# Mixer block with gated recurrence, linear attention, memory attention and output projection

A Trainium2 kernel in Tile, and a series of changes to it. Each change is traced through the code, then its result is given.

The kernel normalises prompt, sample and memory rows, transposes them into `hh` and `hl`, and runs every large matmul as three products of high and low F32R parts. Weight tiles stream through the two-slot tags `raw`, `hi` and `lo`: `wprep` splits one tile while `wload` fetches up to two ahead. Branches b, a and c run as Python generators that `slot` advances between groups of matmuls, so ScalarE, VectorE and GpSimd work is placed among TensorE work. `down` projects the products, gates them with `sz` tiles and accumulates in `merged`, and `wout_prep` then overwrites `hh` and `hl` with `w_out`. Tile orders the data accesses and gives out slots, and `tc.manual_schedule()` is entered for the whole body.

## The inputs

The reference program's inputs, by name, type and shape:

~~~text
x_prompt: float32 [1, 1024, 1024]
x_sample: float32 [1, 32, 1024]
mem_prompt: float32 [1, 256, 1024]
cache_mem_k: float32 [1, 1, 256, 4, 128]
cache_mem_v: float32 [1, 1, 256, 4, 128]
state_hgrn: float32 [1, 1, 4, 128, 128]
state_conv: float32 [1, 1, 3, 1024]
state_lru: float32 [1, 1, 1024]
g_mix: float32 [1, 1024]
w_in: float32 [1, 1024, 8192]
lb_logits: float32 [2, 512]
g_a_out: float32 [1, 512]
w_a_down: float32 [1, 512, 1024]
w_conv: float32 [1, 4, 1024]
b_conv: float32 [1, 1024]
w_lru_r: float32 [1, 16, 64, 64]
b_lru_r: float32 [1, 1024]
w_lru_i: float32 [1, 16, 64, 64]
b_lru_i: float32 [1, 1024]
lru_lambda: float32 [1, 1024]
w_b_down: float32 [1, 1024, 1024]
g_mem: float32 [1, 1024]
w_mem_k: float32 [1, 1024, 512]
w_mem_v: float32 [1, 1024, 512]
w_c_down: float32 [1, 512, 1024]
w_out: float32 [1, 1024, 1024]
g_final: float32 [1024]
~~~

## The kernel

This version passes the check below.

~~~python
from contextlib import ExitStack
import concourse.bass as bass
import concourse.tile as tile
from concourse import mybir
from concourse._compat import with_exitstack
F32 = mybir.dt.float32
F32R = mybir.dt.float32r
U32 = mybir.dt.uint32
AF = mybir.ActivationFunctionType
OP = mybir.AluOpType
AX = mybir.AxisListType
PS = bass.MemoryType.PSUM
D = 1024
NSMP = 32
GN = (384, 384, 288)
EPS = 1e-6
V_BCONV, V_BR, V_BI, V_LAM, V_WC, V_SC, V_SL, V_LB, V_GA = 0, 8, 16, 24, 32, 64, 88, 96, 104
NV = 108
C_QA, C_FA, C_VA, C_GA, C_XB, C_GB, C_QC, C_GC, C_ZA, C_ZB, C_ZC = (
    0, 512, 1024, 1536, 2048, 3072, 4096, 4608, 5120, 6144, 7168)
T_BUFS, T2_BUFS = 45, 24
@with_exitstack
def kernel_body(ctx: ExitStack, tc: tile.TileContext, I, O):
    nc = tc.nc
    const = ctx.enter_context(tc.tile_pool(name="const", bufs=1))
    hpool = ctx.enter_context(tc.tile_pool(name="hT", bufs=1))
    wpool = ctx.enter_context(tc.tile_pool(name="w", bufs=2))
    kvp = ctx.enter_context(tc.tile_pool(name="kv", bufs=6))
    small = ctx.enter_context(tc.tile_pool(name="small", bufs=6))
    dense = ctx.enter_context(tc.tile_pool(name="dense", bufs=3, space=PS))
    aux = ctx.enter_context(tc.tile_pool(name="aux", bufs=5, space=PS))
    ctx.enter_context(tc.manual_schedule())
    def copy_r(out, in_):
        nc.scalar.activation(out, in_, AF.Copy)
    def sub_r(out, a, hi, eng=None):
        (eng or nc.vector).tensor_tensor(out, a, hi.bitcast(F32), op=OP.subtract)
    def split(hi, lo, x, eng=None):
        copy_r(hi, x)
        sub_r(lo, x, hi, eng)
    def mms(ps, pairs):
        n = len(pairs)
        out = []
        for i, (ah, al, bh, bl) in enumerate(pairs):
            out.append((ps, ah, bh, i == 0, False))
            out.append((ps, ah, bl, False, False))
            out.append((ps, al, bh, False, i == n - 1))
        return out
    def issue(ms):
        for ps, a, b, st, sp in ms:
            nc.tensor.matmul(ps, a, b, start=st, stop=sp)
    def mm3(ps, pairs):
        issue(mms(ps, pairs))
    def abank(name):
        return aux.tile([128, 512], F32, tag="a", name=name)
    def dbank(name):
        return dense.tile([128, 512], F32, tag="d", name=name)
    slow, fast = [], []
    def advance(lst):
        for g in list(lst):
            try:
                next(g)
            except StopIteration:
                lst.remove(g)
    def start(gen, quick=False):
        (fast if quick else slow).append(gen)
    def slot(ms, after=None):
        if len(ms) > 12:
            h = len(ms) // 2
            issue(ms[:h])
            advance(fast)
            issue(ms[h:])
        else:
            issue(ms)
        advance(fast)
        advance(slow)
        if after is not None:
            after()
    loaded, prepped = {}, {}
    wtiles = []
    def wload(n):
        if n >= len(wtiles) or n in loaded:
            return
        src, r0, kt, c0 = wtiles[n]
        raw = wpool.tile([128, 8, 128], F32, tag="raw", name="wraw")
        nc.sync.dma_start(raw[:, :kt, :], src[r0:r0 + kt * 128, c0:c0 + 128].rearrange("(k p) c -> p k c", p=128))
        loaded[n] = raw
    def wprep(n, eng=None):
        if n >= len(wtiles) or n in prepped:
            return
        wload(n)
        raw = loaded.pop(n)
        kt = wtiles[n][2]
        hi = wpool.tile([128, 8, 128], F32R, tag="hi", name="whi")
        lo = wpool.tile([128, 8, 128], F32R, tag="lo", name="wlo")
        split(hi[:, :kt, :], lo[:, :kt, :], raw[:, :kt, :], eng)
        loaded[n] = None
        prepped[n] = (hi, lo)
        wload(n + 1)
        wload(n + 2)
    wcur = [0]
    def wtile(slots, eng=None):
        n = wcur[0]
        wcur[0] += 1
        wprep(n, eng)
        w = prepped[n]
        for i, (mk, after) in enumerate(slots):
            def then(i=i, after=after):
                if i == 0:
                    wprep(n + 1, eng)
                if after is not None:
                    after()
            slot(mk(w), then)
    ident = const.tile([128, 128], F32, name="ident")
    neghalf = const.tile([128, 1], F32, name="neghalf")
    nc.gpsimd.memset(neghalf, -0.5)
    nc.gpsimd.memset(ident, 1.0)
    nc.gpsimd.affine_select(ident, ident, pattern=[[1, 128]], compare_op=OP.is_equal, fill=0.0,
                            base=0, channel_multiplier=-1)
    def rsqrt(ss, n, scale):
        v = small.tile([128, 1], F32, tag="rsv", name="rsv")
        r = small.tile([128, 1], F32, tag="rsr", name="rsr")
        nc.gpsimd.tensor_scalar(v[:n], ss[:n], scale, EPS, op0=OP.mult, op1=OP.add)
        nc.gpsimd.tensor_tensor(r[:n], v[:n], neghalf[:n], op=OP.pow)
        return r
    w_in = I["w_in"][0]
    for wname in ("w_mem_k", "w_mem_v"):
        for j in range(4):
            wtiles.append((I[wname][0], 0, 8, j * 128))
    def plan_b(i):
        wtiles.append((w_in, 0, 8, C_XB + i * 128))
        wtiles.append((w_in, 0, 8, C_GB + i * 128))
    def plan_down(src, r0, zoff, ahead):
        if zoff is not None:
            for it in range(ahead):
                wtiles.append((w_in, 0, 8, zoff + it * 128))
        for it in range(8):
            if zoff is not None and it + ahead < 8:
                wtiles.append((w_in, 0, 8, zoff + (it + ahead) * 128))
            wtiles.append((src, r0, 4, it * 128))
    AH_B, AH_A, AH_C = 3, 3, 3
    for i in range(5):
        plan_b(i)
    plan_down(I["w_b_down"][0], 0, None, 0)
    for i in range(5, 8):
        plan_b(i)
    plan_down(I["w_b_down"][0], 512, C_ZB, AH_B)
    for j in range(4):
        for c in (C_FA, C_VA, C_QA, C_GA):
            wtiles.append((w_in, 0, 8, c + j * 128))
    plan_down(I["w_a_down"][0], 0, C_ZA, AH_A)
    for j in range(4):
        for c in (C_GC, C_QC):
            wtiles.append((w_in, 0, 8, c + j * 128))
    plan_down(I["w_c_down"][0], 0, C_ZC, AH_C)
    hh = [hpool.tile([128, 8, GN[g]], F32R, name=f"hh{g}") for g in range(3)]
    hl = [hpool.tile([128, 8, GN[g]], F32R, name=f"hl{g}") for g in range(3)]
    kvt = [kvp.tile([128, 3, 128], F32, tag="t", name=f"kvt{i}") for i in range(6)]
    def kv(u):
        return kvt[u // 3][:, u % 3, :]
    VT = const.tile([128, NV], F32, name="VT")
    sneg = const.tile([128, 8], F32, name="sneg")
    spos = const.tile([128, 8], F32, name="spos")
    lb = const.tile([128, 4], F32, name="lb")
    oml = const.tile([128, 4], F32, name="oml")
    def vcol(i):
        return VT[:, i:i + 1]
    with tc.tile_pool(name="ph0", bufs=3, reuse_waits="tile") as ph0:
        def bcast(src, name):
            t = ph0.tile([128, D], F32, tag=name, bufs=1, name=name)
            nc.sync.dma_start(t, bass.AP(tensor=src.tensor, offset=src.offset, ap=[[0, 128], [1, D]]))
            return t
        gts = {}
        xsrc = [I["x_prompt"][0, t * 128:(t + 1) * 128, :] for t in range(8)] + [I["x_sample"][0]]
        jobs = [(I["mem_prompt"][0, t * 128:(t + 1) * 128, :], 128, "gm", hh[2], hl[2], t * 128) for t in range(2)]
        jobs += [(xsrc[t], 128 if t < 8 else NSMP, "gx", hh[t // 3], hl[t // 3], (t % 3) * 128) for t in range(9)]
        xts, hts, rss, pts = {}, {}, {}, {}
        def n_load(s):
            src, n = jobs[s][0], jobs[s][1]
            xts[s] = ph0.tile([128, D], F32, tag="xt", name="xt")
            nc.sync.dma_start(xts[s][:n], src)
        def n_sq(s):
            n = jobs[s][1]
            ht = hts[s] = ph0.tile([128, D], F32, tag="ht", name="ht")
            ss = small.tile([128, 1], F32, tag="ss", name="ss")
            nc.scalar.activation(ht[:n], xts[s][:n], AF.Square, scale=1.0 / 32.0, accum_out=ss[:n])
            rss[s] = rsqrt(ss, n, 1.0)
        def n_mul(s):
            n = jobs[s][1]
            nc.vector.scalar_tensor_tensor(hts[s][:n], xts[s][:n], rss[s][:n], gts[jobs[s][2]][:n],
                                           op0=OP.mult, op1=OP.mult)
        def n_tr(s):
            n = jobs[s][1]
            pts[s] = []
            for q in range(2):
                pt = abank("pt").rearrange("p (k c) -> p k c", c=128)
                for kk in range(4):
                    k = q * 4 + kk
                    nc.tensor.transpose(pt[:, kk, :n], hts[s][:n, k * 128:(k + 1) * 128], ident[:n, :n])
                pts[s].append(pt)
        def n_out(s):
            _, n, _, dh, dl, off = jobs[s]
            for q in range(2):
                pt = pts[s][q]
                a, b = dh[:, q * 4:q * 4 + 4, off:off + n], dl[:, q * 4:q * 4 + 4, off:off + n]
                copy_r(a, pt[:, :, :n])
                sub_r(b, pt[:, :, :n], a)
        warm = ph0.tile([128, 1], F32, bufs=1, name="warm")
        nc.scalar.activation(warm, neghalf, AF.Square)
        n_load(0)
        gts["gm"] = bcast(I["g_mem"], "gm")
        n_load(1)
        wload(0)
        n_load(2)
        gts["gx"] = bcast(I["g_mix"], "gx")
        wload(1)
        nj = len(jobs)
        def norm_step(s):
            if s < nj:
                n_sq(s)
            if 0 <= s - 1 < nj:
                n_mul(s - 1)
                n_tr(s - 1)
            if 2 <= s + 2 < nj and s >= 1:
                n_load(s + 2)
            if 0 <= s - 2 < nj:
                n_out(s - 2)
        vt = ph0.tile([NV, 128], F32, bufs=1, name="vt")
        def load_vecs():
            for r, s in ((V_BCONV, I["b_conv"][0]), (V_BR, I["b_lru_r"][0]), (V_BI, I["b_lru_i"][0]),
                         (V_LAM, I["lru_lambda"][0]), (V_SL, I["state_lru"][0, 0]), (V_GA, I["g_a_out"][0])):
                nc.sync.dma_start(vt[r:r + s.shape[0] // 128, :], s.rearrange("(r c) -> r c", c=128))
            nc.sync.dma_start(vt[V_WC:V_WC + 32, :], I["w_conv"][0].rearrange("j (r c) -> (j r) c", c=128))
            nc.sync.dma_start(vt[V_SC:V_SC + 24, :], I["state_conv"][0, 0].rearrange("j (r c) -> (j r) c", c=128))
            nc.sync.dma_start(vt[V_LB:V_LB + 8, :], I["lb_logits"].rearrange("j (r c) -> (j r) c", c=128))
        def vec_consts():
            pt = abank("ptvec")
            nc.tensor.transpose(pt[:, :NV], vt, ident[:NV, :NV])
            nc.vector.tensor_copy(VT, pt[:, :NV])
            yield
            lam = VT[:, V_LAM:V_LAM + 8]
            ab, e, q, q2, acc, mx = (ph0.tile([128, 8], F32, bufs=1, name=f"tq{i}") for i in range(6))
            l0, l1 = VT[:, V_LB:V_LB + 4], VT[:, V_LB + 4:V_LB + 8]
            t0, t1, m4 = (ph0.tile([128, 4], F32, bufs=1, name=f"tl{i}") for i in range(3))
            nc.vector.tensor_scalar(ab, lam, -1.0, None, op0=OP.mult)
            nc.vector.tensor_scalar(mx, ab, 0.0, None, op0=OP.max)
            nc.vector.tensor_tensor(ab, ab, lam, op=OP.max)
            nc.vector.tensor_tensor(m4, l0, l1, op=OP.max)
            nc.vector.tensor_tensor(t0, l0, m4, op=OP.subtract)
            nc.vector.tensor_tensor(t1, l1, m4, op=OP.subtract)
            yield
            nc.scalar.activation(e, ab, AF.Exp, scale=-1.0)
            nc.scalar.activation(t0, t0, AF.Exp)
            nc.scalar.activation(t1, t1, AF.Exp)
            yield
            nc.vector.tensor_tensor(t1, t0, t1, op=OP.add)
            nc.vector.reciprocal(t1, t1)
            nc.vector.tensor_tensor(lb, t0, t1, op=OP.mult)
            nc.vector.tensor_scalar(oml, lb, -1.0, 1.0, op0=OP.mult, op1=OP.add)
            nc.vector.tensor_scalar(q, e, 2.0, None, op0=OP.add)
            nc.vector.reciprocal(q, q)
            nc.vector.tensor_tensor(q, q, e, op=OP.mult)
            nc.vector.tensor_tensor(q2, q, q, op=OP.mult)
            nc.vector.memset(acc, 1.0 / 15.0)
            for c in (13, 11, 9, 7, 5, 3, 1):
                nc.vector.tensor_tensor(acc, acc, q2, op=OP.mult)
                nc.vector.tensor_scalar(acc, acc, 1.0 / c, None, op0=OP.add)
            nc.vector.tensor_tensor(acc, acc, q, op=OP.mult)
            nc.vector.scalar_tensor_tensor(acc, acc, 2.0, mx, op0=OP.mult, op1=OP.add)
            nc.vector.tensor_scalar(spos, acc, 8.0, None, op0=OP.mult)
            nc.vector.tensor_scalar(sneg, acc, -8.0, None, op0=OP.mult)
        def mem_evac(which, j, ps):
            cm = ph0.tile([128, 2, 128], F32, tag="cm", name="cm")
            nc.scalar.activation(cm, ps[:, :256].rearrange("p (a b) -> p a b", b=128), AF.Copy)
            yield
            pt = abank("ptm").rearrange("p (k c) -> p k c", c=128)
            for h in range(2):
                nc.tensor.transpose(pt[:, h, :], cm[:, h, :], ident)
            om = ph0.tile([128, 2, 128], F32, tag="om", name="om")
            nc.vector.tensor_copy(om, pt[:, 0:2, :])
            for h in range(2):
                nc.gpsimd.tensor_copy(kv(j * 4 + which * 2 + h), (cm if which == 0 else om)[:, h, :])
            yield
            nc.sync.dma_start(O[5 + which][0, 0, :, j, :].rearrange("(a p) d -> p a d", p=128), om)
        for s in range(4):
            norm_step(s)
        wprep(0)
        load_vecs()
        def feed():
            for s in range(4, 10):
                norm_step(s)
                yield
        start(feed())
        for n in range(8):
            which, j = divmod(n, 4)
            ps = dbank("psmem")
            def mk(w, ps=ps):
                return mms(ps[:, :256], [(w[0][:, k, :], w[1][:, k, :], hh[2][:, k, :256], hl[2][:, k, :256])
                                         for k in range(8)])
            if n == 3:
                start(vec_consts())
            wtile([(mk, lambda which=which, j=j, ps=ps: start(mem_evac(which, j, ps)))],
                  nc.gpsimd if n % 2 else None)
        pre = {}
        w = prepped[wcur[0]]
        for g in range(2):
            ps = pre[g] = dbank("psxb")[:, :GN[g]]
            mm3(ps, [(w[0][:, k, :], w[1][:, k, :], hh[g][:, k, :], hl[g][:, k, :]) for k in range(8)])
            if g == 0:
                norm_step(10)
                advance(slow)
        norm_step(11)
        norm_step(12)
        while slow:
            advance(slow)
    tp = ctx.enter_context(tc.tile_pool(name="t", bufs=1, reuse_waits="tile"))
    phase = ExitStack()
    def next_phase(name, bufs):
        phase.close()
        return phase.enter_context(tc.tile_pool(name=name, bufs=bufs, reuse_waits="tile"))
    def T(g, name, dt=F32):
        if g < 2:
            return tp.tile([128, 384], dt, tag="t", bufs=T_BUFS, name=name)
        return tp.tile([128, 288], dt, tag="t2", bufs=T2_BUFS, name=name)
    def inproj_slots(name, out, after=None):
        r = []
        for g in range(3):
            def mk(w, g=g):
                if g in pre:
                    out[name, g] = pre.pop(g)
                    return []
                ps = dbank(name)[:, :GN[g]]
                out[name, g] = ps
                return mms(ps, [(w[0][:, k, :], w[1][:, k, :], hh[g][:, k, :], hl[g][:, k, :]) for k in range(8)])
            r.append((mk, (lambda g=g: after(g)) if after else None))
        return r
    def prod_split(x, g):
        ph, pl = T(g, "ph", F32R), T(g, "pl", F32R)
        split(ph, pl, x)
        return ph, pl
    bp = next_phase("bp", 1)
    ST = const.tile([128, 64], F32, name="ST")
    stv = ST.rearrange("p (r i) -> p i r", i=8)
    scv = VT[:, V_SC:V_SC + 24].rearrange("p (j r) -> p r j", r=8)
    graw = [bp.tile([128, 128], F32, name=f"graw{i}") for i in range(2)]
    for t in graw:
        nc.gpsimd.memset(t, 0.0)
    def gate_load(i):
        if i < 8:
            for t, nm in ((0, "w_lru_r"), (1, "w_lru_i")):
                for b in range(2):
                    s = slice(b * 64, b * 64 + 64)
                    nc.sync.dma_start(graw[t][s, s], I[nm][0, 2 * i + b])
    gate_load(0)
    merged = [[None] * 3 for _ in range(8)]
    prods_b = {}
    def branch_b(i):
        R = {}
        xc, xh, xl, pr, pi, r, ig, th, sg, gw = {}, {}, {}, {}, {}, {}, {}, {}, {}, []
        prev = [None]
        def evac_x(g):
            ps, npr = R["psxb", g], (384 if g < 2 else 256)
            xbp = bp.tile([128, 388], F32, tag="xbp", bufs=2, name="xbp")
            xc[g] = T(g, "xc")
            nc.scalar.activation(xc[g], ps, AF.Identity, scale=vcol(V_WC + 24 + i), bias=vcol(V_BCONV + i))
            nc.scalar.activation(xbp[:, 3:3 + npr], ps[:, :npr], AF.Copy)
            if g == 0:
                nc.gpsimd.memset(xbp[:, 0:3], 0.0)
            else:
                nc.gpsimd.tensor_copy(xbp[:, 0:3], prev[0][:, 384:387])
            segs = [(0, 0, npr)]
            if g == 2:
                nc.scalar.activation(xbp[:, 262:294], ps[:, 256:288], AF.Copy)
                nc.gpsimd.tensor_copy(xbp[:, 259:262], scv[:, i, :])
                segs.append((259, 256, 32))
                nc.gpsimd.tensor_copy(stv[:, i, 0:3], xbp[:, 256:259])
                nc.gpsimd.tensor_copy(stv[:, i, 4:7], xbp[:, 291:294])
            prev[0] = xbp
            for j in range(3):
                for si, so, sn in segs:
                    nc.vector.scalar_tensor_tensor(xc[g][:, so:so + sn], xbp[:, si + j:si + j + sn],
                                                   vcol(V_WC + j * 8 + i), xc[g][:, so:so + sn],
                                                   op0=OP.mult, op1=OP.add)
        def splitx(g):
            xh[g], xl[g] = T(g, "xh", F32R), T(g, "xl", F32R)
            split(xh[g], xl[g], xc[g])
        def gates(g):
            n = GN[g]
            pr[g], pi[g] = abank("pr")[:, :n], abank("pi")[:, :n]
            mm3(pr[g], [(gw[0][0], gw[0][1], xh[g], xl[g])])
            mm3(pi[g], [(gw[1][0], gw[1][1], xh[g], xl[g])])
        def sigs(g):
            r[g], ig[g], th[g] = T(g, "r"), T(g, "ig"), T(g, "th")
            nc.scalar.activation(r[g], pr[g], AF.Sigmoid, bias=vcol(V_BR + i))
            nc.scalar.activation(ig[g], pi[g], AF.Sigmoid, bias=vcol(V_BI + i))
            nc.scalar.activation(th[g], r[g], AF.Tanh, scale=spos[:, i:i + 1])
            nc.gpsimd.tensor_tensor(ig[g], ig[g], xc[g], op=OP.mult)
        def evac_g(g):
            sg[g] = T(g, "sgb")
            nc.scalar.activation(sg[g], R["psgb", g], AF.Sigmoid)
            nc.vector.tensor_tensor(sg[g], sg[g], R["psgb", g], op=OP.mult)
        def chain():
            for t in range(2):
                gh = bp.tile([128, 128], F32R, tag=f"gh{t}", name="gh")
                gl = bp.tile([128, 128], F32R, tag=f"gl{t}", name="gl")
                split(gh, gl, graw[t])
                gw.append((gh, gl))
            gate_load(i + 1)
            evac_x(0)
            yield
            splitx(0)
            evac_x(1)
            yield
            gates(0)
            splitx(1)
            evac_x(2)
            yield
            sigs(0)
            gates(1)
            splitx(2)
            evac_g(0)
            yield
            sigs(1)
            gates(2)
            evac_g(1)
            yield
            sigs(2)
            evac_g(2)
            yield
            for g in range(3):
                nc.scalar.activation(r[g], r[g], AF.Exp, scale=sneg[:, i:i + 1])
                nc.gpsimd.tensor_tensor(xc[g], r[g], r[g], op=OP.mult)
                nc.vector.scalar_tensor_tensor(th[g], xc[g], 1.0, th[g], op0=OP.add, op1=OP.mult)
            yield
            hprev = 0.0
            for g in range(3):
                nc.scalar.activation(th[g], th[g], AF.Sqrt)
                if g == 0:
                    nc.gpsimd.memset(th[g][:, 0:1], 1.0)
                nc.vector.tensor_tensor(ig[g], ig[g], th[g], op=OP.mult)
                hs, a, u, npr = xc[g], r[g], ig[g], (384 if g < 2 else 256)
                nc.vector.tensor_tensor_scan(hs[:, :npr], a[:, :npr], u[:, :npr], hprev, op0=OP.mult, op1=OP.add)
                hprev = hs[:, npr - 1:npr]
                if g == 2:
                    nc.vector.tensor_tensor_scan(hs[:, 256:288], a[:, 256:288], u[:, 256:288], vcol(V_SL + i),
                                                 op0=OP.mult, op1=OP.add)
                    nc.gpsimd.tensor_copy(ST[:, 24 + i:25 + i], hs[:, 255:256])
                    nc.gpsimd.tensor_copy(ST[:, 56 + i:57 + i], hs[:, 287:288])
            yield
            out = []
            for g in range(3):
                nc.vector.tensor_tensor(sg[g], sg[g], xc[g], op=OP.mult)
                out.append(prod_split(sg[g], g))
            prods_b[i] = out
        wtile(inproj_slots("psxb", R, lambda g: start_now(chain()) if g == 0 else None))
        wtile(inproj_slots("psgb", R))
    def start_now(gen):
        next(gen)
        start(gen)
    nlo = [0]
    def down(prods, zoff, mode, ahead, fp=None):
        zs = {}
        def ztile(it):
            R = {}
            zs[it] = {}
            def after(g):
                s = zs[it][g] = T(g, "sz")
                nc.scalar.activation(s, R["psz", g], AF.Sigmoid)
            wtile(inproj_slots("psz", R, after))
        def evac(it, g, ps):
            if mode == "first":
                m = merged[it][g] = T(g, "m")
                nc.scalar.activation(m, ps, AF.Copy)
                return
            m, z = merged[it][g], zs[it][g]
            if mode == "second":
                nc.vector.tensor_tensor(m, m, ps, op=OP.add)
                nc.gpsimd.tensor_tensor(m, m, z, op=OP.mult)
                return
            nc.vector.tensor_tensor(z, z, ps, op=OP.mult)
            if mode == "mid":
                nc.gpsimd.tensor_tensor(m, m, z, op=OP.add)
                return
            nc.vector.tensor_tensor(m, m, z, op=OP.add)
            ph = T(g, "mhi", F32R)
            if nlo[0] < 12 and not (g < 2 and it % 2):
                pl = (kvp if nlo[0] % 2 else fp).tile([128, 384], F32R, tag="t", name="mlo")[:, :GN[g]]
                nlo[0] += 1
            else:
                pl = T(g, "mlo", F32R)
            split(ph, pl, m)
            merged[it][g] = (ph, pl)
        if zoff is not None:
            for it in range(ahead):
                ztile(it)
        if fp is not None:
            assert not slow and not fast, (slow, fast)
            fp = fp()
        for it in range(8):
            if zoff is not None and it + ahead < 8:
                ztile(it + ahead)
            if mode == "last" and it + ahead == 8:
                start(wout_prep())
            slots = []
            for g in range(3):
                box = {}
                def mk(w, g=g, box=box):
                    ps = box["ps"] = dbank("psdn")[:, :GN[g]]
                    return mms(ps, [(w[0][:, k, :], w[1][:, k, :], prods[k][g][0], prods[k][g][1]) for k in range(4)])
                slots.append((mk, lambda it=it, g=g, box=box: evac(it, g, box["ps"])))
            wtile(slots)
    for i in range(5):
        branch_b(i)
    down([prods_b[i] for i in range(4)], None, "first", 0)
    for i in range(5, 8):
        branch_b(i)
    so = const.tile([64, 128], F32, name="so")
    def state_out():
        for _ in range(5):
            yield
        pt = abank("ptst")
        nc.tensor.transpose(pt[:64, :128], ST, ident)
        nc.vector.tensor_copy(so, pt[:64, :128])
        yield
        for r0, nr, dst in ((0, 24, O[3][0, 0].rearrange("j (r c) -> (j r) c", c=128)),
                            (24, 8, O[4][0, 0].rearrange("(r c) -> r c", c=128)),
                            (32, 24, O[8][0, 0].rearrange("j (r c) -> (j r) c", c=128)),
                            (56, 8, O[9][0, 0].rearrange("(r c) -> r c", c=128))):
            nc.sync.dma_start(dst, so[r0:r0 + nr, :])
    start(state_out())
    class Lazy:
        def __init__(self, f):
            self.f = f
        def __getitem__(self, k):
            return self.f(k)
    down(Lazy(lambda k: prods_b[4 + k]), C_ZB, "second", AH_B)
    ap = next_phase("ap", 2)
    bd = ap.tile([128, 128], F32, bufs=1, name="bd")
    nc.gpsimd.memset(bd, 1.0)
    nc.gpsimd.affine_select(bd, bd, pattern=[[1, 128]], compare_op=OP.is_ge, fill=0.0,
                            base=0, channel_multiplier=-1)
    nc.gpsimd.memset(bd[0:64, 64:128], 0.0)
    attm = [ap.tile([128, 128], F32, bufs=1, name=f"attm{i}") for i in range(2)]
    for t in attm:
        nc.gpsimd.memset(t, 0.0)
    rm = ap.tile([128, 384], F32, bufs=1, name="rm")
    nc.gpsimd.memset(rm, 1.0)
    nc.gpsimd.memset(rm.rearrange("p (c t) -> p c t", t=64)[:, :, 0:1], 0.0)
    natt = [0]
    prods_a = {}
    def branch_a(j):
        R = {}
        f, lf, b, eb, kg, kd, va, qg, sg, el = {}, {}, {}, {}, {}, {}, {}, {}, {}, {}
        vs = ap.tile([32, 128], F32, tag="vs", name="vs")
        S0 = ap.tile([128, 128], F32, tag="S0", bufs=1, name="S0")
        def c64(t, g):
            nf = 6 if g < 2 else 4
            return t[:, :nf * 64].rearrange("p (c t) -> p c t", t=64), nf
        def ev_va(g):
            vT = T(g, "vT")
            nc.scalar.activation(vT, R["psva", g], AF.Copy)
            va[g] = vT
        def tr_va(g):
            n, vT = GN[g], va[g]
            pt = abank("ptv")
            for c in range(0, n, 128):
                m = min(128, n - c)
                nc.tensor.transpose(pt[:m, c:c + 128], vT[:, c:c + m], ident)
            v = va[g] = T(g, "v")
            w = min(n, 384) if g < 2 else 256
            nc.vector.tensor_copy(v[:, :w], pt[:, :w])
            if g == 2:
                nc.vector.tensor_copy(vs, pt[:32, 256:384])
        def ev_qa(g):
            q = qg[g] = T(g, "q")
            nc.scalar.activation(q, R["psqa", g], AF.Sigmoid)
            nc.vector.tensor_tensor(q, q, R["psqa", g], op=OP.mult)
            nc.vector.tensor_tensor(q, q, eb[g], op=OP.mult)
        def ev_ga(g):
            s = sg[g] = T(g, "sga")
            nc.scalar.activation(s, R["psga", g], AF.Sigmoid)
            nc.vector.tensor_tensor(s, s, R["psga", g], op=OP.mult)
        def chain():
            nc.sync.dma_start(S0, I["state_hgrn"][0, 0, j])
            for g in range(3):
                f[g] = T(g, "f")
                nc.scalar.activation(f[g], R["psfa", g], AF.Sigmoid)
                nc.vector.tensor_scalar(f[g], f[g], oml[:, j:j + 1], lb[:, j:j + 1], op0=OP.mult, op1=OP.add)
                if g < 2:
                    yield
            yield
            for g in range(3):
                lf[g], b[g] = T(g, "lf"), T(g, "b")
                nc.scalar.activation(lf[g], f[g], AF.Ln)
                nc.vector.tensor_tensor_scan(b[g], rm[:, :GN[g]], lf[g], 0.0, op0=OP.mult, op1=OP.add)
                nc.gpsimd.tensor_scalar(f[g], f[g], -1.0, 1.0, op0=OP.mult, op1=OP.add)
            ev_va(0)
            yield
            for g in range(3):
                eb[g], kg[g] = T(g, "eb"), T(g, "kg")
                nc.scalar.activation(eb[g], b[g], AF.Exp)
                nc.scalar.activation(kg[g], b[g], AF.Exp, scale=-1.0)
                bv, nf = c64(b[g], g)
                lv, _ = c64(lf[g], g)
                nc.vector.tensor_tensor(lv, bv[:, :, 63:64].to_broadcast([128, nf, 64]), bv, op=OP.subtract)
                if g == 2:
                    nc.vector.tensor_scalar(lf[g][:, 256:288], b[g][:, 256:288], -1.0, b[g][:, 287:288],
                                            op0=OP.mult, op1=OP.add)
            tr_va(0)
            ev_va(1)
            yield
            for g in range(3):
                kd[g] = lf[g]
                nc.scalar.activation(kd[g], lf[g], AF.Exp)
                ev, nf = c64(eb[g], g)
                el[g] = small.tile([128, 8], F32, tag="el", bufs=6, name="el")
                nc.gpsimd.tensor_copy(el[g][:, :nf], ev[:, :, 63])
                if g == 2:
                    nc.gpsimd.tensor_copy(el[g][:, 4:5], eb[g][:, 287:288])
                nc.vector.tensor_tensor(kg[g], kg[g], f[g], op=OP.mult)
                nc.gpsimd.tensor_tensor(kd[g], kd[g], f[g], op=OP.mult)
            tr_va(1)
            ev_va(2)
            yield
            tr_va(2)
            ev_qa(0)
            yield
            start(hgrn(), True)
            ev_qa(1)
            yield
            ev_qa(2)
            yield
            for g in range(3):
                ev_ga(g)
                yield
        def hgrn():
            qg2, kd2, elp, on = {}, {}, {}, {}
            def prep(g):
                npair = 3 if g < 2 else 2
                w = npair * 128
                qg2[g], kd2[g] = T(g, "qg2"), T(g, "kd2")
                v4 = lambda t: t[:, :w].rearrange("p (c h t) -> p c h t", h=2, t=64)
                eh = el[g][:, :2 * npair].rearrange("p (c h) -> p c h", h=2)
                bc = lambda h: eh[:, :, h:h + 1].to_broadcast([128, npair, 64])
                nc.gpsimd.tensor_scalar(v4(kd2[g])[:, :, 1, :], v4(kd[g])[:, :, 1, :], 1.0, 0.0, op0=OP.mult, op1=OP.add)
                nc.gpsimd.tensor_tensor(v4(kd2[g])[:, :, 0, :], v4(kd[g])[:, :, 0, :], bc(1), op=OP.mult)
                nc.gpsimd.tensor_scalar(v4(qg2[g])[:, :, 0, :], v4(qg[g])[:, :, 0, :], 1.0, 0.0, op0=OP.mult, op1=OP.add)
                nc.gpsimd.tensor_tensor(v4(qg2[g])[:, :, 1, :], v4(qg[g])[:, :, 1, :], bc(0), op=OP.mult)
                elp[g] = small.tile([128, 4], F32, tag="elp", name="elp")
                nc.gpsimd.tensor_tensor(elp[g][:, :npair], eh[:, :, 0], eh[:, :, 1], op=OP.mult)
            units = [(g, c) for g in range(3) for c in range(3)]
            nu = len(units)
            pu, po, at, kt, rs, Ss = {}, {}, {}, {}, {}, {-1: None}
            def geo(u):
                g, c = units[u]
                smp = g == 2 and c == 2
                return g, c, smp, (32 if smp else 128), slice(c * 128, c * 128 + (32 if smp else 128))
            def u0(u):
                g, c, smp, m, sl = geo(u)
                p = pu[u] = abank("pu")
                nc.tensor.matmul(p[:m, 0:m], kg[g][:, sl], qg[g][:, sl], start=True, stop=True)
                if not smp:
                    c0 = c * 128
                    nc.tensor.matmul(p[0:64, 128:192], kd[g][:, c0:c0 + 64], qg[g][:, c0 + 64:c0 + 128],
                                     start=True, stop=True)
                nc.tensor.transpose(p[:m, 192:320], kd[g][:, sl] if smp else kd2[g][:, sl], ident)
            def u1(u):
                g, c, smp, m, sl = geo(u)
                a = at[u] = attm[u % 2]
                nc.vector.copy_predicated(a[:m, :m], bd[:m, :m].bitcast(U32), pu[u][:m, 0:m])
                if not smp:
                    nc.vector.tensor_copy(a[0:64, 64:128], pu[u][0:64, 128:192])
                kt[u] = ap.tile([128, 128], F32, tag="kt", name="kt")
                nc.scalar.activation(kt[u][:m], pu[u][:m, 192:320], AF.Copy)
            def u2(u):
                g, c, smp, m, sl = geo(u)
                vv = vs if smp else va[g][:, sl]
                S = S0 if smp else Ss[u - 1]
                po[u] = abank("po")
                nc.tensor.matmul(pu[u][:, 320:448], kt[u][:m], vv, start=True, stop=True)
                nc.tensor.matmul(po[u][:m, 0:128], at[u][:m, :m], vv, start=True, stop=(S is None))
                if S is not None:
                    nc.tensor.matmul(po[u][:m, 0:128], qg[g][:, sl] if smp else qg2[g][:, sl], S,
                                     start=False, stop=True)
            def u3(u):
                g, c, smp, m, sl = geo(u)
                S = S0 if smp else Ss[u - 1]
                Sn = Ss[u] = ap.tile([128, 128], F32, tag="S", bufs=3, name="S")
                if S is None:
                    nc.vector.tensor_copy(Sn, pu[u][:, 320:448])
                else:
                    dec = el[g][:, 4:5] if smp else elp[g][:, c:c + 1]
                    nc.vector.scalar_tensor_tensor(Sn, S, dec, pu[u][:, 320:448], op0=OP.mult, op1=OP.add)
                if smp:
                    nc.sync.dma_start(O[7][0, 0, j], Sn)
                elif u == 7:
                    nc.sync.dma_start(O[2][0, 0, j], Sn)
                sq = ap.tile([128, 128], F32, tag="sq", bufs=1, name="sq")
                ss = small.tile([128, 1], F32, tag="ss", name="ss")
                nc.scalar.activation(sq[:m], po[u][:m, 0:128], AF.Square, accum_out=ss[:m])
                rs[u] = rsqrt(ss, m, 1.0 / 128.0)
            def u4(u):
                g, c, smp, m, sl = geo(u)
                if c == 0:
                    on[g] = T(0, "on")
                nc.vector.tensor_scalar(on[g][:m, c * 128:c * 128 + 128], po[u][:m, 0:128], rs[u][:m], None, op0=OP.mult)
            def fin(g):
                n = GN[g]
                pot = abank("pot")
                for c in range(3):
                    m = 32 if (g == 2 and c == 2) else 128
                    nc.tensor.transpose(pot[:, c * 128:c * 128 + m], on[g][:m, c * 128:c * 128 + 128], ident[:m, :m])
                s = sg[g]
                nc.vector.scalar_tensor_tensor(s, pot[:, :n], vcol(V_GA + j), s, op0=OP.mult, op1=OP.mult)
                prods_a[j][g] = prod_split(s, g)
            prods_a[j] = {}
            prep(0)
            yield
            yield
            for t in range(nu + 4):
                if t < nu:
                    u0(t)
                if 0 <= t - 1 < nu:
                    u2(t - 1)
                if 0 <= t - 2 < nu:
                    u4(t - 2)
                if 0 <= t - 1 < nu:
                    u3(t - 1)
                if t < nu:
                    u1(t)
                if t in (1, 3):
                    prep((t + 1) // 2)
                if t >= 5 and (t - 5) % 3 == 0:
                    fin((t - 5) // 3)
                yield
        wtile(inproj_slots("psfa", R, lambda g: start_now(chain()) if g == 0 else None))
        wtile(inproj_slots("psva", R))
        wtile(inproj_slots("psqa", R))
        wtile(inproj_slots("psga", R))
    for j in range(4):
        branch_a(j)
    down(Lazy(lambda k: prods_a[k]), C_ZA, "mid", AH_A)
    scl = 128.0 ** -0.5
    cp = next_phase("cp", 1)
    prods_c = {}
    def branch_c(j):
        R, q, sg, W = {}, {}, {}, {}
        def ev_gc(g):
            s = sg[g] = T(g, "sgc")
            nc.scalar.activation(s, R["psgc", g], AF.Tanh, scale=0.5)
            nc.vector.scalar_tensor_tensor(s, s, 1.0, R["psgc", g], op0=OP.add, op1=OP.mult)
        def ev_qc(g):
            q[g] = (T(g, "qh", F32R), T(g, "ql", F32R))
            split(q[g][0], q[g][1], R["psqc", g])
            if g == 2:
                W["qs"] = cp.tile([128, 32], F32, tag="qsm", name="qsm")
                nc.vector.tensor_copy(W["qs"], R["psqc", 2][:, 256:288])
        def kvsplit(w):
            h = cp.tile([128, 2, 128], F32R, tag=f"m{w}h", name="mh")
            l = cp.tile([128, 2, 128], F32R, tag=f"m{w}l", name="ml")
            for u in range(2):
                split(h[:, u], l[:, u], kv(j * 4 + w * 2 + u))
            W[w] = (h.rearrange("p a d -> p (a d)"), l.rearrange("p a d -> p (a d)"))
        def chain():
            W["ck"] = cp.tile([128, 2, 128], F32, tag="ck", name="ck")
            nc.sync.dma_start(W["ck"], I["cache_mem_k"][0, 0, :, j, :].rearrange("(a p) d -> p a d", p=128))
            for g in range(3):
                ev_gc(g)
                if g == 2:
                    kvsplit(0)
                yield
            ptc = abank("ptc")
            for a in range(2):
                nc.tensor.transpose(ptc[:, a * 128:(a + 1) * 128], W["ck"][:, a, :], ident)
            ev_qc(0)
            W["ckt"] = cp.tile([128, 256], F32, tag="ckt", name="ckt")
            nc.vector.tensor_copy(W["ckt"], ptc[:, :256])
            yield
            start(attn())
            ev_qc(1)
            yield
            W["cv"] = cp.tile([128, 2, 128], F32, tag="cv", name="cv")
            nc.sync.dma_start(W["cv"], I["cache_mem_v"][0, 0, :, j, :].rearrange("(a p) d -> p a d", p=128))
            kvsplit(1)
            ev_qc(2)
            yield
        def attn():
            prods_c[j] = {}
            ex, prt, po = {}, {}, {}
            def units(g):
                return [(c * 128, 128) for c in range(3 if g < 2 else 2)] + ([(256, 32)] if g == 2 else [])
            def scores(g):
                pa, pb = abank("pssa"), abank("pssb")
                reg = [pa[:, 0:256], pa[:, 256:512], pb[:, 0:256]]
                for i, (c0, m) in enumerate(units(g)):
                    ps = reg[i]
                    if m == 128:
                        mm3(ps, [(q[g][0][:, c0:c0 + 128], q[g][1][:, c0:c0 + 128], W[0][0], W[0][1])])
                    else:
                        nc.tensor.matmul(ps[:m], W["qs"], W["ckt"], start=True, stop=True)
                for i, (c0, m) in enumerate(units(g)):
                    mx = small.tile([128, 1], F32, tag="mx", name="mx")
                    nc.vector.reduce_max(mx[:m], reg[i][:m], axis=AX.X)
                    nb = small.tile([128, 1], F32, tag="nb", name="nb")
                    nc.gpsimd.tensor_scalar(nb[:m], mx[:m], -scl, None, op0=OP.mult)
                    ex[g, i] = cp.tile([128, 256], F32, tag="ex", bufs=3, name="ex")
                    sm = small.tile([128, 1], F32, tag="sm", name="sm")
                    nc.scalar.activation(ex[g, i][:m], reg[i][:m], AF.Exp, scale=scl, bias=nb[:m], accum_out=sm[:m])
                    ex[g, i, "s"] = sm
            def scale_(g):
                for i, (c0, m) in enumerate(units(g)):
                    ri = small.tile([128, 1], F32, tag="ri", name="ri")
                    nc.vector.reciprocal(ri[:m], ex[g, i, "s"][:m])
                    nc.vector.tensor_scalar(ex[g, i][:m], ex[g, i][:m], ri[:m], None, op0=OP.mult)
            def trans(g):
                npr = 384 if g < 2 else 256
                prt[g] = []
                for a in range(2):
                    pt = abank("ptp")
                    for i, (c0, m) in enumerate(units(g)):
                        nc.tensor.transpose(pt[:, c0:c0 + m], ex[g, i][:m, a * 128:(a + 1) * 128], ident[:m, :m])
                    h_, l_ = T(g, "prh", F32R), T(g, "prl", F32R)
                    split(h_[:, :npr], l_[:, :npr], pt[:, :npr])
                    if g == 2:
                        W["pr", a] = cp.tile([128, 32], F32, tag=f"prs{a}", name="prs")
                        nc.vector.tensor_copy(W["pr", a], pt[:, 256:288])
                    prt[g].append((h_[:, :npr], l_[:, :npr]))
            def pv(g):
                npr = 384 if g < 2 else 256
                po[g] = abank("poc")
                mm3(po[g][:, :npr], [(W[1][0][:, a * 128:a * 128 + 128], W[1][1][:, a * 128:a * 128 + 128],
                                      prt[g][a][0], prt[g][a][1]) for a in range(2)])
                if g == 2:
                    for a in range(2):
                        nc.tensor.matmul(po[g][:, 256:288], W["cv"][:, a, :], W["pr", a], start=(a == 0), stop=(a == 1))
                s = sg[g]
                nc.vector.scalar_tensor_tensor(s, s, 0.5, po[g][:, :GN[g]], op0=OP.mult, op1=OP.mult)
                prods_c[j][g] = prod_split(s, g)
            scores(0)
            yield
            scale_(0)
            trans(0)
            yield
            pv(0)
            scores(1)
            yield
            scale_(1)
            trans(1)
            yield
            pv(1)
            scores(2)
            yield
            scale_(2)
            trans(2)
            yield
            pv(2)
        wtile(inproj_slots("psgc", R, lambda g: start_now(chain()) if g == 0 else None))
        wtile(inproj_slots("psqc", R))
    for j in range(4):
        branch_c(j)
    wo_at = [(c // 3, (c % 3) * 128) if c < 6 else (2, (c - 6) * 128) for c in range(8)]
    xs = [I["x_prompt"][0, t * 128:(t + 1) * 128, :] for t in range(8)] + [I["x_sample"][0]]
    os_ = [O[0][0, t * 128:(t + 1) * 128, :] for t in range(8)] + [O[1][0]]
    xf = {}
    G = {}
    def wout_prep():
        raws = {}
        def ld(c):
            if c < 8:
                raws[c] = wpool.tile([128, 8, 128], F32, tag="raw", name="wraw")
                nc.sync.dma_start(raws[c], I["w_out"][0, :, c * 128:(c + 1) * 128].rearrange("(k p) c -> p k c", p=128))
        ld(0)
        ld(1)
        yield
        for c in range(8):
            g, o = wo_at[c]
            split(hh[g][:, :, o:o + 128], hl[g][:, :, o:o + 128], raws[c])
            ld(c + 2)
            yield
    def xload(t):
        if t < 9:
            n = 128 if t < 8 else NSMP
            xf[t] = wpool.tile([128, D], F32, tag="raw", name="xf")
            nc.sync.dma_start(xf[t][:n], xs[t])
    down(Lazy(lambda k: prods_c[k]), C_ZC, "last", AH_C, lambda: next_phase("fp", 6))
    while slow or fast:
        advance(fast)
        advance(slow)
    gf = wpool.tile([128, D], F32, tag="hi", name="gf")
    s_ = I["g_final"]
    nc.sync.dma_start(gf, bass.AP(tensor=s_.tensor, offset=s_.offset, ap=[[0, 128], [1, D]]))
    xload(0)
    xload(1)
    nsp = ((0, 0, 384), (1, 384, 384), (2, 768, 256))
    for t in range(9):
        n = 128 if t < 8 else NSMP
        g, o = t // 3, (t % 3) * 128
        x = xf[t]
        y = wpool.tile([128, D], F32, tag="lo", name="yf")
        s3 = small.tile([128, 3], F32, tag="s3", name="s3")
        for gi, c0, cn in nsp:
            ps = dbank("psout")
            ms = mms(ps[:n, :cn], [(merged[k][g][0][:, o:o + n], merged[k][g][1][:, o:o + n],
                                    hh[gi][:, k, :cn], hl[gi][:, k, :cn]) for k in range(8)])
            def after(ps=ps, c0=c0, cn=cn, gi=gi, n=n, x=x, y=y, s3=s3):
                nc.vector.tensor_tensor(x[:n, c0:c0 + cn], x[:n, c0:c0 + cn], ps[:n, :cn], op=OP.add)
                nc.scalar.activation(y[:n, c0:c0 + cn], x[:n, c0:c0 + cn], AF.Square, scale=1.0 / 32.0,
                                     accum_out=s3[:n, gi:gi + 1])
            slot(ms, after)
        def fin(t=t, n=n, x=x, y=y, s3=s3):
            ss = small.tile([128, 1], F32, tag="ss", name="ss")
            nc.gpsimd.tensor_tensor(ss[:n], s3[:n, 0:1], s3[:n, 1:2], op=OP.add)
            nc.gpsimd.tensor_tensor(ss[:n], ss[:n], s3[:n, 2:3], op=OP.add)
            rs = rsqrt(ss, n, 1.0)
            nc.vector.scalar_tensor_tensor(y[:n], x[:n], rs[:n], gf[:n], op0=OP.mult, op1=OP.mult)
            nc.sync.dma_start(os_[t], y[:n])
            xload(t + 2)
        fin()
    phase.close()
_INS = ['x_prompt', 'x_sample', 'mem_prompt', 'cache_mem_k', 'cache_mem_v', 'state_hgrn', 'state_conv', 'state_lru',
        'g_mix', 'w_in', 'lb_logits', 'g_a_out', 'w_a_down', 'w_conv', 'b_conv', 'w_lru_r', 'b_lru_r', 'w_lru_i',
        'b_lru_i', 'lru_lambda', 'w_b_down', 'g_mem', 'w_mem_k', 'w_mem_v', 'w_c_down', 'w_out', 'g_final']
_OUTS = [(1, 1024, 1024), (1, 32, 1024), (1, 1, 4, 128, 128), (1, 1, 3, 1024), (1, 1, 1024), (1, 1, 256, 4, 128),
         (1, 1, 256, 4, 128), (1, 1, 4, 128, 128), (1, 1, 3, 1024), (1, 1, 1024)]
def kernel(**inputs):
    import numpy as _np
    import concourse.bacc as _bacc
    from concourse.bass_utils import run_bass_kernel_spmd as _run
    nc = _bacc.Bacc("TRN2", target_bir_lowering=False, num_devices=1)
    arrays, ins = {}, {}
    for name in _INS:
        a = _np.ascontiguousarray(inputs[name])
        arrays[f"in_{name}"] = a
        ins[name] = nc.dram_tensor(f"in_{name}", a.shape, mybir.dt.from_np(a.dtype), kind="ExternalInput").ap()
    outs = [nc.dram_tensor(f"out_{i}", s, F32, kind="ExternalOutput").ap() for i, s in enumerate(_OUTS)]
    with tile.TileContext(nc) as tc:
        kernel_body(tc, ins, outs)
    r = _run(nc, [arrays], core_ids=[0])
    return tuple(r.results[0][f"out_{i}"] for i in range(len(_OUTS)))
~~~

## The check

Each version is built for the chip and then run in the instruction-level simulator with its race detector on. The run must end, and the outputs must be finite and agree with the reference within bounds. A version can fail by a data race (a PSUM bank conflict among them), a semaphore race, a deadlock, NaN or inf, wrong values, a read of memory that it has not written, or a refusal by the build. The simulator fills memory that was never written with NaN and refuses most reads of bytes that still belong to an earlier tile. Tile gives a tile its slot at its first write; tiles of one tag take their slots in the order in which the code first writes them, while other ready work may be reordered; a deadlock over slots is found when the kernel is built.

## Change 1, to the kernel above

~~~diff
--- before.py
+++ after.py
@@ -137,7 +137,7 @@
             if zoff is not None and it + ahead < 8:
                 wtiles.append((w_in, 0, 8, zoff + (it + ahead) * 128))
             wtiles.append((src, r0, 4, it * 128))
-    AH_B, AH_A, AH_C = 3, 3, 3
+    AH_B, AH_A, AH_C = 3, 3, 4
     for i in range(5):
         plan_b(i)
     plan_down(I["w_b_down"][0], 0, None, 0)
~~~

The change raises `AH_C` from 3 to 4, so the last `down` computes four z tiles before its loop and starts `wout_prep` one iteration earlier. Two things are to be checked: whether the live tiles of tag `t` stay within `T_BUFS` in first-write order through `evac`, and whether the `raw` slots shared by `wload` and `ld` are always freed without waiting on a later `raw` tile.

At `it` = 3 tag `t` holds 16 product tiles, ten `m`, six `mhi`, two `mlo` and ten `sz`, 44 in all. The add in `evac` frees `z` before `mhi` and `mlo` are written, so the peak is 45, equal to `T_BUFS`.

Call the `w_c_down` tiles d0 to d7. d3's first slot preps d4 and loads d6, so `raw` holds d5 and d6 when `wout_prep` starts. In d4's first slot `advance(slow)` issues `ld(0)` and `ld(1)`; `then` splits d5 and loads d7. The second slot adds `ld(2)`. d5's slot passes to `ld(0)`, after chunk 0's split to `ld(1)`, after chunk 1's split to d7.

Now d6 and d7 hold both slots. d5's first slot issues chunk 2's `copy_r` before `wprep` of d6. `tc.manual_schedule()`, going by its name, leaves that order as written, and the Trainium skill (PSUM — Partial Sum Buffer) states that ScalarE's queue is strict FIFO. Chunk 2 waits for `ld(2)`, `ld(2)` for d6's slot, and d6's split stands behind chunk 2; d7's comes later still.

Verdict: it deadlocks.

Result: the version deadlocked.

~~~text
DeadlockException: Deadlock detected!
Tile wraw_11272 (needed by I-11273, InstDMACopy from kernel.py::870) is waiting for a slot of tag 'raw' of pool 'w' (bufs=2); all of that tag's slots are held by wraw_11182, wraw_11249.
If the tiles on a line above must be live at the same time, raise bufs= for their tag or give some of them another tag.
  line 935, in kernel: with tile.TileContext(nc) as tc:
~~~

## Change 2, to the kernel above

~~~diff
--- before.py
+++ after.py
@@ -55,6 +55,7 @@
     def dbank(name):
         return dense.tile([128, 512], F32, tag="d", name=name)
     slow, fast = [], []
+    par = [0]
     def advance(lst):
         for g in list(lst):
             try:
@@ -72,7 +73,9 @@
         else:
             issue(ms)
         advance(fast)
-        advance(slow)
+        par[0] = (par[0] + 1) % 2 if len(ms) == 12 else 0
+        if par[0] == 0:
+            advance(slow)
         if after is not None:
             after()
     loaded, prepped = {}, {}
@@ -137,7 +140,7 @@
             if zoff is not None and it + ahead < 8:
                 wtiles.append((w_in, 0, 8, zoff + (it + ahead) * 128))
             wtiles.append((src, r0, 4, it * 128))
-    AH_B, AH_A, AH_C = 3, 3, 3
+    AH_B, AH_A, AH_C = 3, 3, 4
     for i in range(5):
         plan_b(i)
     plan_down(I["w_b_down"][0], 0, None, 0)
@@ -410,21 +413,21 @@
             splitx(0)
             evac_x(1)
             yield
-            gates(0)
             splitx(1)
             evac_x(2)
             yield
-            sigs(0)
-            gates(1)
+            gates(0)
             splitx(2)
             evac_g(0)
-            yield
+            sigs(0)
+            yield
+            gates(1)
+            evac_g(1)
             sigs(1)
+            yield
             gates(2)
-            evac_g(1)
-            yield
+            evac_g(2)
             sigs(2)
-            evac_g(2)
             yield
             for g in range(3):
                 nc.scalar.activation(r[g], r[g], AF.Exp, scale=sneg[:, i:i + 1])
@@ -480,7 +483,7 @@
             if mode == "mid":
                 nc.gpsimd.tensor_tensor(m, m, z, op=OP.add)
                 return
-            nc.vector.tensor_tensor(m, m, z, op=OP.add)
+            nc.gpsimd.tensor_tensor(m, m, z, op=OP.add)
             ph = T(g, "mhi", F32R)
             if nlo[0] < 12 and not (g < 2 and it % 2):
                 pl = (kvp if nlo[0] % 2 else fp).tile([128, 384], F32R, tag="t", name="mlo")[:, :GN[g]]
@@ -499,7 +502,7 @@
             if zoff is not None and it + ahead < 8:
                 ztile(it + ahead)
             if mode == "last" and it + ahead == 8:
-                start(wout_prep())
+                start(wout_prep(), True)
             slots = []
             for g in range(3):
                 box = {}
@@ -835,24 +838,16 @@
                 s = sg[g]
                 nc.vector.scalar_tensor_tensor(s, s, 0.5, po[g][:, :GN[g]], op0=OP.mult, op1=OP.mult)
                 prods_c[j][g] = prod_split(s, g)
-            scores(0)
-            yield
-            scale_(0)
-            trans(0)
-            yield
-            pv(0)
-            scores(1)
-            yield
-            scale_(1)
-            trans(1)
-            yield
-            pv(1)
-            scores(2)
-            yield
-            scale_(2)
-            trans(2)
-            yield
-            pv(2)
+            for t in range(8):
+                if t in (2, 4, 6):
+                    trans(t // 2 - 1)
+                if t in (3, 5, 7):
+                    pv(t // 2 - 1)
+                if t in (0, 2, 4):
+                    scores(t // 2)
+                    scale_(t // 2)
+                if t < 7:
+                    yield
         wtile(inproj_slots("psgc", R, lambda g: start_now(chain()) if g == 0 else None))
         wtile(inproj_slots("psqc", R))
     for j in range(4):
@@ -873,7 +868,7 @@
         yield
         for c in range(8):
             g, o = wo_at[c]
-            split(hh[g][:, :, o:o + 128], hl[g][:, :, o:o + 128], raws[c])
+            split(hh[g][:, :, o:o + 128], hl[g][:, :, o:o + 128], raws[c], nc.gpsimd if c % 2 else None)
             ld(c + 2)
             yield
     def xload(t):
~~~

The change raises `AH_C` to 4, advances `slow` on alternate 12-matmul slots, reorders `chain` in `branch_b` and `attn`, makes `wout_prep` quick, and moves some work to GpSimd. Two things are to be checked: whether tag `t` stays within `T_BUFS` with the additional `sz` tiles, and whether the earlier `wout_prep` shares `raw` with the remaining `w_c_down` loads without a circular wait.

Five z tiles are live in each `down` iteration up to `it` = 3. There tag `t` holds 16 products, ten `m`, ten `sz`, six `mhi` and two `mlo`, 44 tiles. The GpSimd add frees `z` before the split, so `mhi` and `mlo` raise the count to 45 of 45. The tag holds.

With d0 to d7 for the `w_c_down` tiles, `raw` contains d5 and d6 when `wout_prep` enters `fast`. A 12-matmul slot advances `fast` once, whatever `par` is. d4's first slot issues `ld(0)`, `ld(1)`, then splits d5 and loads d7; its second slot splits chunk 0 and issues `ld(2)`. One slot goes d5, `ld(0)`, `ld(1)`, d7, while d6 keeps the other.

`ld(2)` needs d6 or d7 gone. d6 is read by the `wprep` in d5's first slot, after `advance(fast)` has issued chunk 2's `copy_r`, which reads `ld(2)`. With `tc.manual_schedule()` and the strict FIFO that the Trainium skill (TensorE: Matmul & The Clock Gate) gives ScalarE, chunk 2 blocks d6's `copy_r`, which blocks `ld(2)`, which blocks chunk 2.

Verdict: it deadlocks.

Result: the version deadlocked.

~~~text
DeadlockException: Deadlock detected!
Tile wraw_11272 (needed by I-11273, InstDMACopy from kernel.py::865) is waiting for a slot of tag 'raw' of pool 'w' (bufs=2); all of that tag's slots are held by wraw_11182, wraw_11249.
If the tiles on a line above must be live at the same time, raise bufs= for their tag or give some of them another tag.
  line 930, in kernel: with tile.TileContext(nc) as tc:
~~~

## Change 3, to the kernel above

~~~diff
--- before.py
+++ after.py
@@ -55,6 +55,7 @@
     def dbank(name):
         return dense.tile([128, 512], F32, tag="d", name=name)
     slow, fast = [], []
+    par = [0]
     def advance(lst):
         for g in list(lst):
             try:
@@ -72,7 +73,9 @@
         else:
             issue(ms)
         advance(fast)
-        advance(slow)
+        par[0] = (par[0] + 1) % 2 if len(ms) == 12 else 0
+        if par[0] == 0:
+            advance(slow)
         if after is not None:
             after()
     loaded, prepped = {}, {}
@@ -410,21 +413,21 @@
             splitx(0)
             evac_x(1)
             yield
-            gates(0)
             splitx(1)
             evac_x(2)
             yield
-            sigs(0)
-            gates(1)
+            gates(0)
             splitx(2)
             evac_g(0)
-            yield
+            sigs(0)
+            yield
+            gates(1)
+            evac_g(1)
             sigs(1)
+            yield
             gates(2)
-            evac_g(1)
-            yield
+            evac_g(2)
             sigs(2)
-            evac_g(2)
             yield
             for g in range(3):
                 nc.scalar.activation(r[g], r[g], AF.Exp, scale=sneg[:, i:i + 1])
@@ -480,7 +483,7 @@
             if mode == "mid":
                 nc.gpsimd.tensor_tensor(m, m, z, op=OP.add)
                 return
-            nc.vector.tensor_tensor(m, m, z, op=OP.add)
+            nc.gpsimd.tensor_tensor(m, m, z, op=OP.add)
             ph = T(g, "mhi", F32R)
             if nlo[0] < 12 and not (g < 2 and it % 2):
                 pl = (kvp if nlo[0] % 2 else fp).tile([128, 384], F32R, tag="t", name="mlo")[:, :GN[g]]
@@ -499,7 +502,7 @@
             if zoff is not None and it + ahead < 8:
                 ztile(it + ahead)
             if mode == "last" and it + ahead == 8:
-                start(wout_prep())
+                start(wout_prep(), True)
             slots = []
             for g in range(3):
                 box = {}
@@ -835,24 +838,16 @@
                 s = sg[g]
                 nc.vector.scalar_tensor_tensor(s, s, 0.5, po[g][:, :GN[g]], op0=OP.mult, op1=OP.mult)
                 prods_c[j][g] = prod_split(s, g)
-            scores(0)
-            yield
-            scale_(0)
-            trans(0)
-            yield
-            pv(0)
-            scores(1)
-            yield
-            scale_(1)
-            trans(1)
-            yield
-            pv(1)
-            scores(2)
-            yield
-            scale_(2)
-            trans(2)
-            yield
-            pv(2)
+            for t in range(8):
+                if t in (2, 4, 6):
+                    trans(t // 2 - 1)
+                if t in (3, 5, 7):
+                    pv(t // 2 - 1)
+                if t in (0, 2, 4):
+                    scores(t // 2)
+                    scale_(t // 2)
+                if t < 7:
+                    yield
         wtile(inproj_slots("psgc", R, lambda g: start_now(chain()) if g == 0 else None))
         wtile(inproj_slots("psqc", R))
     for j in range(4):
@@ -873,7 +868,7 @@
         yield
         for c in range(8):
             g, o = wo_at[c]
-            split(hh[g][:, :, o:o + 128], hl[g][:, :, o:o + 128], raws[c])
+            split(hh[g][:, :, o:o + 128], hl[g][:, :, o:o + 128], raws[c], nc.gpsimd if c % 2 else None)
             ld(c + 2)
             yield
     def xload(t):
~~~

The change advances `slow` on alternate 12-matmul slots, reorders `chain` in `branch_b` and `attn`, makes `wout_prep` quick, and moves some adds and subtracts to GpSimd. Two things are to be checked: whether single-slot `cp` tags such as `m1h` and `cv` are freed by `pv(2)` without depending on the next branch's tiles, and whether `slow` generators finish before their products are read.

`attn` now takes eight calls. For branch j the first falls in its third `psqc` slot, and the eighth, `pv(2)`, in the slot after branch j+1's third `psqc` slot. In that third slot `kvsplit(1)` and the `cv` load of j+1 are issued and wait for `pv(2)` of j. Before it TensorE has `trans(2)` of j, `scores(0)` of j+1 and one 24-matmul slot. These need `ex`, `q[0]`, `m0h` and weights prepared before that third slot; the splits of `trans(2)` stand before `kvsplit(1)`, as `attn` of j precedes `chain` of j+1 in `slow`. Two `ptp`, two score banks and `poc` make five of five in `aux`. `pv(2)` runs and frees both tags. `kvsplit(0)` of j+1, issued in its third `psgc` slot, waits likewise for `scores(2)` of j one slot later; `trans(1)` stands before that with its `ex` ready, and two `ptp`, two score banks and the `poc` of `pv(0)` again make five.

A 24-matmul slot sets `par` to 0 and advances `slow`. `chain` in `branch_b` has nine calls, six in its own slots, so `prods_b[3]` exists before the first `down`. Branch 4 gets its last three there in slots 2, 4 and 6; `prods_b[4]` is read in the second `down`. The last `attn` ends in the seventh of nine `psz` slots before the assert.

Verdict: it passes the check.

Result: the version passed the check.

## Change 4, on top of change 3

~~~diff
--- before.py
+++ after.py
@@ -55,7 +55,6 @@
     def dbank(name):
         return dense.tile([128, 512], F32, tag="d", name=name)
     slow, fast = [], []
-    par = [0]
     def advance(lst):
         for g in list(lst):
             try:
@@ -73,9 +72,7 @@
         else:
             issue(ms)
         advance(fast)
-        par[0] = (par[0] + 1) % 2 if len(ms) == 12 else 0
-        if par[0] == 0:
-            advance(slow)
+        advance(slow)
         if after is not None:
             after()
     loaded, prepped = {}, {}
@@ -413,21 +410,21 @@
             splitx(0)
             evac_x(1)
             yield
+            gates(0)
             splitx(1)
             evac_x(2)
             yield
-            gates(0)
+            sigs(0)
+            gates(1)
             splitx(2)
             evac_g(0)
-            sigs(0)
-            yield
-            gates(1)
+            yield
+            sigs(1)
+            gates(2)
             evac_g(1)
-            sigs(1)
-            yield
-            gates(2)
+            yield
+            sigs(2)
             evac_g(2)
-            sigs(2)
             yield
             for g in range(3):
                 nc.scalar.activation(r[g], r[g], AF.Exp, scale=sneg[:, i:i + 1])
@@ -483,7 +480,7 @@
             if mode == "mid":
                 nc.gpsimd.tensor_tensor(m, m, z, op=OP.add)
                 return
-            nc.gpsimd.tensor_tensor(m, m, z, op=OP.add)
+            nc.vector.tensor_tensor(m, m, z, op=OP.add)
             ph = T(g, "mhi", F32R)
             if nlo[0] < 12 and not (g < 2 and it % 2):
                 pl = (kvp if nlo[0] % 2 else fp).tile([128, 384], F32R, tag="t", name="mlo")[:, :GN[g]]
@@ -502,7 +499,7 @@
             if zoff is not None and it + ahead < 8:
                 ztile(it + ahead)
             if mode == "last" and it + ahead == 8:
-                start(wout_prep(), True)
+                start(wout_prep())
             slots = []
             for g in range(3):
                 box = {}
@@ -868,7 +865,7 @@
         yield
         for c in range(8):
             g, o = wo_at[c]
-            split(hh[g][:, :, o:o + 128], hl[g][:, :, o:o + 128], raws[c], nc.gpsimd if c % 2 else None)
+            split(hh[g][:, :, o:o + 128], hl[g][:, :, o:o + 128], raws[c])
             ld(c + 2)
             yield
     def xload(t):
~~~

The change restores the every-slot `advance(slow)`, the earlier gate order, the Vector add and subtract, and the slow `wout_prep`, keeping the eight-step `attn`. Two things are to be checked: whether the last `attn` finishes within the `psz` slots before the assert in `down`, and whether `cp` tags `ex`, `m1h` and `cv` are released without a circular wait between successive branches.

The last `attn` is put in `slow` by the fifth call of `chain`, in the second `psqc` slot, and `advance` walks a copy of the list, so its first call falls in the third. Calls two to eight use `psz` slots 1 to 7. At `t` = 7 there is no `yield`, so call eight runs `pv(2)` and removes the generator. `AH_C` = 3 gives nine `psz` slots before the assert, and `chain` itself ends in the first.

`ex` has three slots. `trans(g)` reads them in the call that then writes `scores(g + 1)`. Between branches, call seven of j runs `trans(2)` ahead of call one of j+1, because j stands earlier in `slow`.

`kvsplit(1)` and `cv` of j+1 are issued one slot before `pv(2)` of j and wait for it. TensorE meets only `scores(0)` of j+1 and 24 in-projection matmuls first. Their `q[0]`, `m0h` and weights are written ahead of the waiting `kvsplit(1)`, and so are the `prt[2]` splits. Five `aux` banks suffice for two `ptp`, two score banks and `poc`, so `pv(2)` completes and both tags are released. `kvsplit(0)` of j+1 waits in the same way for `scores(2)` of j one slot later; `trans(1)` stands before that with its `ex` ready, and two `ptp`, two score banks and the `poc` of `pv(0)` fit in five.

Verdict: it passes the check.

Result: the version passed the check.

## Change 5, to the kernel above

~~~diff
--- before.py
+++ after.py
@@ -55,6 +55,7 @@
     def dbank(name):
         return dense.tile([128, 512], F32, tag="d", name=name)
     slow, fast = [], []
+    par = [0]
     def advance(lst):
         for g in list(lst):
             try:
@@ -72,7 +73,9 @@
         else:
             issue(ms)
         advance(fast)
-        advance(slow)
+        par[0] = (par[0] + 1) % 2 if len(ms) == 12 else 0
+        if par[0] == 0:
+            advance(slow)
         if after is not None:
             after()
     loaded, prepped = {}, {}
@@ -410,21 +413,21 @@
             splitx(0)
             evac_x(1)
             yield
-            gates(0)
             splitx(1)
             evac_x(2)
             yield
-            sigs(0)
-            gates(1)
+            gates(0)
             splitx(2)
             evac_g(0)
-            yield
+            sigs(0)
+            yield
+            gates(1)
+            evac_g(1)
             sigs(1)
+            yield
             gates(2)
-            evac_g(1)
-            yield
+            evac_g(2)
             sigs(2)
-            evac_g(2)
             yield
             for g in range(3):
                 nc.scalar.activation(r[g], r[g], AF.Exp, scale=sneg[:, i:i + 1])
@@ -480,7 +483,7 @@
             if mode == "mid":
                 nc.gpsimd.tensor_tensor(m, m, z, op=OP.add)
                 return
-            nc.vector.tensor_tensor(m, m, z, op=OP.add)
+            nc.gpsimd.tensor_tensor(m, m, z, op=OP.add)
             ph = T(g, "mhi", F32R)
             if nlo[0] < 12 and not (g < 2 and it % 2):
                 pl = (kvp if nlo[0] % 2 else fp).tile([128, 384], F32R, tag="t", name="mlo")[:, :GN[g]]
@@ -499,7 +502,7 @@
             if zoff is not None and it + ahead < 8:
                 ztile(it + ahead)
             if mode == "last" and it + ahead == 8:
-                start(wout_prep())
+                start(wout_prep(), True)
             slots = []
             for g in range(3):
                 box = {}
@@ -873,7 +876,7 @@
         yield
         for c in range(8):
             g, o = wo_at[c]
-            split(hh[g][:, :, o:o + 128], hl[g][:, :, o:o + 128], raws[c])
+            split(hh[g][:, :, o:o + 128], hl[g][:, :, o:o + 128], raws[c], nc.gpsimd if c % 2 else None)
             ld(c + 2)
             yield
     def xload(t):
~~~

The change advances `slow` on alternate 12-matmul slots, regroups `gates` and `sigs`, makes `wout_prep` quick, and moves the last merge add and odd `w_out` subtractions to GpSimd; `attn` is untouched. Two things are to be checked: whether the fifth `branch_b` chain completes correctly at half rate inside the first `down`, and whether `wout_prep` overwrites `hh` and `hl` only after every `psz` matmul has read them.

`chain` in `branch_b` has nine calls. Six fall in the branch's own `psxb` and `psgb` slots, which for branch 4 have 24 matmuls and set `par` to 0. `gates(g)` comes before `sigs(g)` in calls four to six, and `evac_g(g)` meets the `psgb` bank of that same slot. The first `down` has 24 slots of 12 matmuls, where `par` runs 1, 0, 1, 0. Branch 4 therefore makes calls seven, eight and nine in slots 2, 4 and 6. That `down` reads `prods_b[0]` to `prods_b[3]` only; `prods_b[4]` is first read through `Lazy` in the second one.

With `AH_C` = 3 the last `psz` tile is issued at `it` = 4, and `wout_prep` starts at `it` = 5, where its first call only loads. The first write to `hh` and `hl` is in the second slot of that iteration, so all `psz` matmuls stand before it and Tile makes `copy_r` and the ScalarE, Vector or GpSimd writers wait for those reads. Nine slots give one load call and eight chunk calls. The last `w_c_down` load was issued at `it` = 4, so no `wload` DMA falls among the `ld` calls.

Verdict: it passes the check.

Result: the version passed the check.

## Change 6, on top of change 3

~~~diff
--- before.py
+++ after.py
@@ -73,9 +73,7 @@
         else:
             issue(ms)
         advance(fast)
-        par[0] = (par[0] + 1) % 2 if len(ms) == 12 else 0
-        if par[0] == 0:
-            advance(slow)
+        advance(slow)
         if after is not None:
             after()
     loaded, prepped = {}, {}
~~~

The change makes `slot` call `advance(slow)` every time again, leaving `par` unused and the rest of the version as it was. Two things are to be checked: whether a `branch_b` chain running at full rate through the first `down` takes its `t` and `t2` slots without a circular wait against the `m` tiles, and whether each `R` entry is set before a generator step reads it.

The first `down` has 24 slots of 12 matmuls, each followed by `advance(slow)` and then `evac`. At its start tag `t` holds 16 tiles of `prods_b[0]` to `prods_b[3]` and ten of branch 4: `xc`, `r`, `ig`, `th` and `sg` for two groups. Branch 4's last three calls fall in slots 1 to 3, and only the third writes new tiles, four in `t` and two in `t2`. With two `m` tiles before it, and no release counted, that is 32 of 45, and 8 + 5 + 2 = 15 of 24 in `t2`. Once the temporaries are dead and all `m` tiles written, the counts are 36 and 18. No tile waits for a slot that a later instruction must free.

`mk` stores `out[name, g]` before its matmuls are issued, and `advance(slow)` comes after them. `evac_x(g)` runs in call g + 1 and `evac_g(g)` in call g + 4, each in the slot that sets its entry. The 24-matmul slots already advanced every time in the version it starts from. The added advances fall in `psdn` slots, where branch 4's calls seven to nine read no `R` entry.

Verdict: it passes the check.

Result: the version passed the check.

## Change 7, to the kernel above

~~~diff
--- before.py
+++ after.py
@@ -873,7 +873,7 @@
         yield
         for c in range(8):
             g, o = wo_at[c]
-            split(hh[g][:, :, o:o + 128], hl[g][:, :, o:o + 128], raws[c])
+            split(hh[g][:, :, o:o + 128], hl[g][:, :, o:o + 128], raws[c], nc.gpsimd if c % 2 else None)
             ld(c + 2)
             yield
     def xload(t):
~~~

The change runs the low-part subtraction of odd `w_out` chunks in `wout_prep` on GpSimd instead of Vector. Two things are to be checked: whether every operand of that `sub_r` lies in SBUF with types GpSimd handles as Vector does, and whether each `raw` slot is reloaded by `ld(c + 2)` or `xload` only after both `copy_r` and the GpSimd subtraction have read it.

`sub_r` writes a slice of `hl[g]`, an F32R tile of `hpool`, and reads `raws[c]` from `wpool` and `hh[g]` cast to F32. All three lie in SBUF, which matters because GpSimd cannot access PSUM, as the Trainium skill (PSUM — Partial Sum Buffer) states. The memory loop already passes `nc.gpsimd if n % 2 else None` to the same `split`, with the same F32 inputs, F32R output and [128, 8, 128] shape.

With d0 to d7 for the `w_c_down` tiles, d4's first slot loads d7, so every `wload` DMA precedes `wout_prep`. When it starts in d5's first slot, `raw` holds d6 and d7. That slot issues `ld(0)` and `ld(1)` and then splits d6, which frees a slot for `ld(0)`. Each later `ld(c)` needs at most the split of chunk c - 1, which is issued before chunk c's split on every engine.

A slot is released after all its accessors, so the load that takes an odd chunk's slot waits for both `copy_r` and the GpSimd subtraction, which itself waits for `copy_r` through `hh`. d7 is split in d6's first slot. `xload(0)` follows the loop that empties `slow`, behind all eight chunks.

Verdict: it passes the check.

Result: the version passed the check.
